# A change to a kernel

A Trainium2 kernel in Tile. Each change is traced through the code before it is run; then its result is given, and at the end why.

## The inputs

From the reference program:

~~~python
D_MODEL = 1024
BATCH = 1
SEQ = 1024
DEPTH = 2
MEM_LEN = 256
EPS = 1e-6
Q_BLOCK = 128
A_HEADS = 8
A_QK_DIM = 64
A_V_DIM = 2 * A_QK_DIM
A_WIDTH = A_HEADS * A_V_DIM
B_WIDTH = D_MODEL // 2
CONV_W = 3
C_HEADS = 12
C_DIM = 128
C_WIDTH = C_HEADS * C_DIM
X_HEADS = 4
X_DIM = 128
X_WIDTH = X_HEADS * X_DIM
EVEN_MIX = A_WIDTH + B_WIDTH + X_WIDTH
ODD_MIX = C_WIDTH + X_WIDTH
EVEN_IN = 4 * A_WIDTH + 4 * B_WIDTH + 2 * X_WIDTH
ODD_IN = 4 * C_WIDTH + C_HEADS + 2 * X_WIDTH
kernel_name = "hybrid_diffattn_shortconv_fox_memxattn"
_drawn_inputs = setup_inputs
def setup_inputs(seed: int = 0) -> dict:
    key = jax.random.key(seed)
    ks = jax.random.split(key, 32)
    it = iter(range(32))
    ne = (DEPTH + 1) // 2
    no = DEPTH // 2
    def nrm(shape, scale):
        return scale * jax.random.normal(ks[next(it)], shape, jnp.float32)
    def gain(shape):
        return 1.0 + 0.02 * jax.random.normal(ks[next(it)], shape, jnp.float32)
    return {
        "x": nrm((BATCH, SEQ, D_MODEL), 1.0),
        "mem": nrm((BATCH, MEM_LEN, D_MODEL), 1.0),
        "e_norm_g": gain((ne, D_MODEL)),
        "e_w_in": nrm((ne, D_MODEL, EVEN_IN), D_MODEL ** -0.5),
        "e_w_out": nrm((ne, EVEN_MIX, D_MODEL), EVEN_MIX ** -0.5),
        "e_a_q_norm_g": gain((ne, A_QK_DIM)),
        "e_a_k_norm_g": gain((ne, A_QK_DIM)),
        "e_a_lambda": nrm((ne, 4, A_QK_DIM), 0.1),
        "e_a_out_norm_g": gain((ne, A_V_DIM)),
        "e_b_conv_w": nrm((ne, CONV_W, B_WIDTH), CONV_W ** -0.5),
        "e_b_conv_b": nrm((ne, B_WIDTH), 0.02),
        "e_x_q_norm_g": gain((ne, X_DIM)),
        "e_x_k_norm_g": gain((ne, X_DIM)),
        "e_mem_norm_g": gain((ne, D_MODEL)),
        "e_w_mem_kv": nrm((ne, D_MODEL, 2 * X_WIDTH), D_MODEL ** -0.5),
        "o_norm_g": gain((no, D_MODEL)),
        "o_w_in": nrm((no, D_MODEL, ODD_IN), D_MODEL ** -0.5),
        "o_w_out": nrm((no, ODD_MIX, D_MODEL), ODD_MIX ** -0.5),
        "o_c_q_norm_g": gain((no, C_DIM)),
        "o_c_k_norm_g": gain((no, C_DIM)),
        "o_c_forget_b": 3.0 + nrm((no, C_HEADS), 0.5),
        "o_x_q_norm_g": gain((no, X_DIM)),
        "o_x_k_norm_g": gain((no, X_DIM)),
        "o_mem_norm_g": gain((no, D_MODEL)),
        "o_w_mem_kv": nrm((no, D_MODEL, 2 * X_WIDTH), D_MODEL ** -0.5),
    }
def setup_inputs(seed=0):
    import zlib
    import numpy as np
    out = dict(_drawn_inputs(seed))
    spreads = {}
    factors = {'e_norm_g': 3.353,
     'e_a_q_norm_g': 8.0,
     'e_a_k_norm_g': 8.0,
     'e_a_out_norm_g': 8.0,
     'e_b_conv_b': 8.0,
     'e_x_q_norm_g': 8.0,
     'e_x_k_norm_g': 8.0,
     'e_mem_norm_g': 8.0,
     'o_norm_g': 8.0,
     'o_c_q_norm_g': 8.0,
     'o_c_k_norm_g': 8.0,
     'o_x_q_norm_g': 8.0,
     'o_x_k_norm_g': 8.0,
     'o_mem_norm_g': 8.0}
    for name, (base, spread) in spreads.items():
        noise = np.random.default_rng([zlib.crc32(name.encode()), seed]).standard_normal(out[name].shape)
        drawn = base * np.exp(spread * noise) if base else spread * noise
        out[name] = __import__('jax').numpy.asarray(drawn.astype(out[name].dtype))
    for name, factor in factors.items():
        out[name] = (out[name] * factor).astype(out[name].dtype)
    return out
~~~

## The kernel

This version passes the check below.

~~~python
from contextlib import ExitStack, contextmanager
import concourse.bass as bass
import concourse.tile as tile
from concourse import mybir
from concourse.masks import make_identity
F32 = mybir.dt.float32
F32R = mybir.dt.float32r
AF = mybir.ActivationFunctionType
ALU = mybir.AluOpType
AX = mybir.AxisListType
PSUM = bass.MemoryType.PSUM
DRAM = bass.MemoryType.DRAM
P = 128
T = 1024
D = 1024
KC = D // P
NB = T // P
M = 256
EPS = 1e-6
NEG = -1.0e32
LAM_INIT = 0.2
DEFER = 2
QNB = 4
HP = 8000
AP = 4000
MENG = lambda nc: (nc.vector, nc.gpsimd)
def f32(ap):
    return ap.bitcast(F32)
class Trunk:
    def __init__(self, ctx, tc, io):
        self.tc, self.nc, self.io = tc, tc.nc, io
        nc = self.nc
        self.const = ctx.enter_context(tc.tile_pool(name="const", bufs=1))
        self.up = ctx.enter_context(tc.tile_pool(name="up", bufs=1))
        self.pa = ctx.enter_context(tc.tile_pool(name="pa", bufs=1))
        self.st = ctx.enter_context(tc.tile_pool(name="st", bufs=4))
        self.ps = ctx.enter_context(tc.tile_pool(name="ps", bufs=2, space=PSUM))
        self.dr = ctx.enter_context(tc.tile_pool(name="dr", bufs=1, space=DRAM))
        self.y_dr = [self.dr.tile([16 * P, T], F32, name=f"y_dr{i}") for i in range(2)]
        self.h_dr = self.dr.tile([T, D], F32, name="h_dr")
        self.xm = [self.dr.tile([4, P, 2, M], F32, name=f"xm{i}") for i in range(2)]
        self.on_dr = self.dr.tile([8, T], F32, name="on_dr")
        self.cum_dr = self.dr.tile([12, T], F32, name="cum_dr")
        self.ident = self.const.tile([P, P], F32, name="ident")
        make_identity(nc, self.ident)
        self.ones_r = self.const.tile([P, 2], F32R, name="ones_r")
        nc.vector.tensor_scalar(out=self.ones_r, in0=self.ident[:, :2], scalar1=0.0, scalar2=1.0, op0=ALU.mult, op1=ALU.add)
        self.neghalf = self.const.tile([P, 8], F32, name="neghalf")
        nc.vector.memset(self.neghalf, -0.5)
        self.queue, self.groups = [], 0
        self.attb, self.gorder = 3, (3, 2, 1, 0)
        self.wq_n, self.e1b, self.ptb = 384, 3, 2
    def params(self):
        nc, io = self.nc, self.io
        def col(name, src, n, reps=1):
            t = self.const.tile([P, 1], F32, name=name)
            for r in range(reps):
                nc.sync.dma_start(out=t[r * n:(r + 1) * n, :], in_=src.rearrange("a n -> n a"))
            return t
        def prod(name, a, b, s):
            t = self.const.tile([P, 1], F32, name=name)
            nc.vector.tensor_tensor(out=t, in0=a, in1=b, op=ALU.mult)
            nc.vector.tensor_scalar(out=t, in0=t, scalar1=s, scalar2=None, op0=ALU.mult)
            return t
        self.g_a = prod("g_a", col("aq", io["e_a_q_norm_g"], 64, 2), col("ak", io["e_a_k_norm_g"], 64, 2), 64.0 ** -0.5)
        self.g_c = prod("g_c", col("cq", io["o_c_q_norm_g"], P), col("ck", io["o_c_k_norm_g"], P), float(P) ** -0.5)
        self.g_x = [
            prod("g_x0", col("xq0", io["e_x_q_norm_g"], P), col("xk0", io["e_x_k_norm_g"], P), float(P) ** -0.5),
            prod("g_x1", col("xq1", io["o_x_q_norm_g"], P), col("xk1", io["o_x_k_norm_g"], P), float(P) ** -0.5),
        ]
        og = col("og", io["e_a_out_norm_g"], P)
        self.g_o = self.const.tile([P, 1], F32, name="g_o")
        nc.vector.tensor_scalar(out=self.g_o, in0=og, scalar1=0.5 * (1.0 - LAM_INIT), scalar2=None, op0=ALU.mult)
        self.lam = self.const.tile([P, 1], F32, name="lam")
        self.cw = self.const.tile([P, 4, 3], F32, name="cw")
        for k in range(3):
            nc.sync.dma_start(out=self.cw[:, :, k], in_=io["e_b_conv_w"][0, k].rearrange("(g p) -> p g", p=P))
        self.cb = self.const.tile([P, 4], F32, name="cb")
        nc.sync.dma_start(out=self.cb, in_=io["e_b_conv_b"][0].rearrange("(g p) -> p g", p=P))
        self.fb = self.const.tile([P, 12], F32, name="fb")
        nc.sync.dma_start(out=self.fb, in_=io["o_c_forget_b"].broadcast_to([P, 12]))
    def later(self, groups, fn):
        self.queue.append((self.groups + groups, fn))
    def tick(self):
        self.groups += 1
        while self.queue and self.queue[0][0] <= self.groups:
            self.queue.pop(0)[1]()
    def flush(self):
        while self.queue:
            self.queue.pop(0)[1]()
    def rstd(self, ms, n):
        nc = self.nc
        v = self.st.tile([P, 8], F32, name="rs_v")
        nc.gpsimd.tensor_scalar(out=v[:, :n], in0=ms, scalar1=EPS, scalar2=None, op0=ALU.add)
        r = self.st.tile([P, 8], F32, name="rs_r")
        nc.gpsimd.tensor_tensor(out=r[:, :n], in0=v[:, :n], in1=self.neghalf[:, :n], op=ALU.pow)
        return r[:, :n]
    def split(self, hi, lo, src, lo_eng):
        nc = self.nc
        nc.scalar.activation(out=hi, in_=src, func=AF.Copy)
        lo_eng.tensor_tensor(out=lo, in0=src, in1=f32(hi), op=ALU.subtract)
    def norm_block(self, src, gb, xn, dst_hi, dst_lo):
        nc = self.nc
        ms = self.st.tile([P, 8], F32, name="nb_ms")
        nc.scalar.activation(out=xn, in_=src, func=AF.Square, scale=1.0 / 32.0, accum_out=ms[:, 0:1])
        r = self.rstd(ms[:, 0:1], 1)
        nc.vector.scalar_tensor_tensor(out=xn, in0=src, scalar=r, in1=gb, op0=ALU.mult, op1=ALU.mult)
        for j in range(2):
            tp = self.ps.tile([P, 512], F32, name="pt", tag="t", bufs=3)
            for i in range(4):
                c = 4 * j + i
                nc.tensor.transpose(tp[:, i * P:(i + 1) * P], xn[:, c * P:(c + 1) * P], self.ident)
            tv = tp.rearrange("p (c t) -> p c t", c=4)
            o = 0
            while o < 4:
                (h, n), (l, _) = dst_hi.pop(0), dst_lo.pop(0)
                self.split(h, l, tv[:, o:o + n, :], nc.vector)
                o += n
    def new_u(self):
        self.u = [[self.up.tile([P, KC, 512], F32R, name=f"u{p}{h}", tag="u", bufs=4) for h in range(2)] for p in range(2)]
    def u_blk(self, part, tb):
        return self.u[part][tb // 4][:, :, (tb % 4) * P:(tb % 4 + 1) * P]
    def u_dst(self, tb):
        return [[(self.u_blk(p, tb)[:, 4 * j:4 * j + 4, :], 4) for j in range(2)] for p in range(2)]
    def token_unit(self, w, groups, lhs_hi, lhs_lo, nblk, post, lo_eng=None, together=False):
        nc = self.nc
        n = sum(c for _, c in groups)
        wh, wl = [], []
        per = 2 if 2 * n <= 512 else 1
        for k0 in range(0, KC, per):
            raw = self.pa.tile([P, 512], F32, name="raw", tag="raw", bufs=4)[:, :per * n].rearrange("p (a c) -> p a c", a=per)
            o = 0
            for c0, cn in groups:
                nc.sync.dma_start(out=raw[:, :, o:o + cn], in_=w[k0 * P:(k0 + per) * P, c0:c0 + cn].rearrange("(a p) c -> p a c", p=P))
                o += cn
            for i in range(per):
                hi = self.p1.tile([P, self.wq_n], F32R, name="wqh", tag="wqh", bufs=8)
                lo = self.p1.tile([P, self.wq_n], F32R, name="wql", tag="wql", bufs=8)
                self.split(hi[:, :n], lo[:, :n], raw[:, i, :], lo_eng[(k0 + i) % len(lo_eng)] if lo_eng else nc.gpsimd)
                wh.append(hi[:, :n])
                wl.append(lo[:, :n])
        step = nblk if together else 1
        for t0 in range(0, nblk, step):
            blks = [(tb, self.ps.tile([P, 512], F32, name="pd", tag="ds"[tb - t0], bufs=2), lhs_hi(tb), lhs_lo(tb)) for tb in range(t0, t0 + step)]
            for k in range(KC):
                h, l = wh[k], wl[k]
                for tb, ps, ah, al in blks:
                    nc.tensor.matmul(ps[:, :n], lhsT=ah(k), rhs=h, start=(k == 0), stop=False)
                    nc.tensor.matmul(ps[:, :n], lhsT=ah(k), rhs=l, start=False, stop=False)
                    nc.tensor.matmul(ps[:, :n], lhsT=al(k), rhs=h, start=False, stop=(k == KC - 1))
            for tb, ps, _, _ in blks:
                with self.tc.high_priority(HP):
                    post(tb, ps)
            self.tick()
    def u_lhs(self, part):
        def f(tb):
            blk = self.u_blk(part, tb)
            return lambda k: blk[:, k, :]
        return f
    def feature_unit(self, w, c0, post, halves=(0, 1)):
        nc = self.nc
        wh, wl = [], []
        for j in range(2):
            raw = self.pa.tile([P, 4, P], F32, name="rawf", tag="raw", bufs=4)
            nc.sync.dma_start(out=raw, in_=w[j * 512:(j + 1) * 512, c0:c0 + P].rearrange("(k p) c -> p k c", p=P))
            wh.append(self.pa.tile([P, 4, P], F32R, name="wfh", tag="wfh", bufs=3))
            wl.append(self.pa.tile([P, 4, P], F32R, name="wfl", tag="wfl", bufs=3))
            self.split(wh[j], wl[j], raw, nc.gpsimd)
        for half in halves:
            ps = self.ps.tile([P, 512], F32, name="pd", tag="d", bufs=2)
            uh, ul = self.u[0][half], self.u[1][half]
            for k in range(KC):
                h, l = wh[k // 4][:, k % 4, :], wl[k // 4][:, k % 4, :]
                nc.tensor.matmul(ps, lhsT=h, rhs=uh[:, k, :], start=(k == 0), stop=False)
                nc.tensor.matmul(ps, lhsT=l, rhs=uh[:, k, :], start=False, stop=False)
                nc.tensor.matmul(ps, lhsT=h, rhs=ul[:, k, :], start=False, stop=(k == KC - 1))
            with self.tc.high_priority(HP):
                post(half, ps)
            self.tick()
    def gate_unit(self, w, c0):
        nc = self.nc
        gate = self.p1.tile([P, T], F32, name="gate", tag="gate", bufs=1)
        def post(half, ps):
            self.gate_half(gate[:, half * 512:(half + 1) * 512], ps)
        self.feature_unit(w, c0, post)
        return gate
    def gate_half(self, out, ps):
        nc = self.nc
        th = self.pa.tile([P, 512], F32, name="th", tag="hs", bufs=3)
        nc.scalar.activation(out=th, in_=ps, func=AF.Tanh, scale=0.5)
        nc.vector.scalar_tensor_tensor(out=out, in0=th, scalar=1.0, in1=ps, op0=ALU.add, op1=ALU.mult)
    def evac(self, ps, n):
        raw = self.p1.tile([P, self.wq_n], F32, name="qr", tag="qr", bufs=QNB)
        self.nc.scalar.activation(out=raw[:, :n], in_=ps[:, :n], func=AF.Copy)
        return raw
    def qk_norm(self, x, ng, gs):
        nc = self.nc
        sq = self.p1.tile([P, 256], F32, name="sq", tag="sq", bufs=1)
        nc.scalar.activation(out=sq, in_=x[:, :256], func=AF.Square, scale=float(gs) ** -0.5)
        ms = self.st.tile([P, 8], F32, name="qk_ms")
        nc.vector.tensor_reduce(out=ms[:, :ng], in_=sq.rearrange("p (g c) -> p g c", g=ng), axis=AX.X, op=ALU.add)
        r = self.rstd(ms[:, :ng], ng)
        v = x[:, :256].rearrange("p (g c) -> p g c", g=ng)
        nc.vector.tensor_tensor(out=v, in0=v, in1=r.unsqueeze(2).broadcast_to([P, ng, gs]), op=ALU.mult)
        return x
    def qk_transpose(self, qns, dsts, col):
        nc = self.nc
        tp = self.ps.tile([P, 512], F32, name="pt", tag="t", bufs=3)
        for s in range(2):
            for i in range(2):
                nc.tensor.transpose(tp[:, s * 256 + i * P:s * 256 + (i + 1) * P], qns[i][:, s * P:(s + 1) * P], self.ident)
        for s, (hi, lo, g) in enumerate(dsts):
            src = tp[:, s * 256:(s + 1) * 256]
            h, l = (x[col // 512][:, col % 512:col % 512 + 256] for x in (hi, lo))
            if g is None:
                self.split(h, l, src, nc.vector)
            else:
                nc.scalar.activation(out=h, in_=src, func=AF.Copy, scale=g)
                nc.vector.scalar_tensor_tensor(out=l, in0=src, scalar=g, in1=f32(h), op0=ALU.mult, op1=ALU.subtract)
    def qk_transpose_pairs(self, qns, q, k, g, col):
        nc = self.nc
        tp = self.ps.tile([P, 512], F32, name="pt", tag="t", bufs=3)
        for s in range(2):
            for i in range(2):
                nc.tensor.transpose(tp[:, s * 256 + i * P:s * 256 + (i + 1) * P], qns[i][:, s * P:(s + 1) * P], self.ident)
        q1, q2, k1, k2, kl = (x[col // 512][:, col % 512:col % 512 + 256] for x in q + k)
        top, bot = slice(0, 64), slice(64, P)
        for qt, mine, other in ((q1, top, bot), (q2, bot, top)):
            src = tp[mine, 0:256]
            nc.scalar.activation(out=qt[mine, :], in_=src, func=AF.Copy, scale=g[mine, :])
            nc.vector.scalar_tensor_tensor(out=qt[other, :], in0=src, scalar=g[mine, :], in1=f32(qt[mine, :]), op0=ALU.mult, op1=ALU.subtract)
        for kt, mine, other in ((k1, top, bot), (k2, bot, top)):
            src = tp[mine, 256:512]
            nc.scalar.activation(out=kt[mine, :], in_=src, func=AF.Copy)
            nc.scalar.activation(out=kt[other, :], in_=src, func=AF.Copy)
            nc.vector.tensor_tensor(out=kl[mine, :], in0=src, in1=f32(kt[mine, :]), op=ALU.subtract)
    def att_half(self, name):
        return self.p1.tile([P, 512], F32R, name=name, tag=name, bufs=self.attb)
    def att_tiles(self, *names):
        r = [[None, None] for _ in names]
        for half in range(2):
            for i, n in enumerate(names):
                r[i][half] = self.att_half(n)
        return r
    def mem_kv(self, layer, mem, g, w):
        nc = self.nc
        gb = self.p1.tile([P, T + 4], F32, name="mgb", tag="c1", bufs=1)[:, :D]
        nc.sync.dma_start(out=gb, in_=g.broadcast_to([P, D]))
        um = [[self.p1.tile([P, 4, M], F32R, name="um", tag=t, bufs=n) for _ in range(2)] for t, n in (("E1", self.e1b), ("E2", 2))]
        for b in range(2):
            x = self.p1.tile([P, T], F32, name="mx", tag="E1", bufs=self.e1b)
            nc.sync.dma_start(out=x, in_=mem[b * P:(b + 1) * P, :])
            xn = self.p1.tile([P, T], F32, name="mxn", tag="bias", bufs=1)
            self.norm_block(x, gb, xn, *[[(t[:, :, b * P:(b + 1) * P], 4) for t in um[i]] for i in range(2)])
        def lhs(part):
            return lambda b: (lambda k: um[part][k // 4][:, k % 4, b * P:(b + 1) * P])
        for pr in range(2):
            qns = []
            def post_k(b, ps, pr=pr, qns=qns):
                qns.append(self.qk_norm(self.evac(ps, 256), 2, P))
                if b == 1:
                    tp = self.ps.tile([P, 512], F32, name="pt", tag="t", bufs=3)
                    for s in range(2):
                        for i in range(2):
                            nc.tensor.transpose(tp[:, s * 256 + i * P:s * 256 + (i + 1) * P], qns[i][:, s * P:(s + 1) * P], self.ident)
                    kt = self.pa.tile([P, 512], F32, name="mkt", tag="hs", bufs=3)
                    nc.scalar.activation(out=kt, in_=tp, func=AF.Copy)
                    for s in range(2):
                        nc.sync.dma_start(out=self.xm[layer][2 * pr + s, :, 0, :], in_=kt[:, s * 256:(s + 1) * 256])
            self.token_unit(w, [(pr * 256, 256)], lhs(0), lhs(1), 2, post_k, MENG(nc), True)
            def post_v(b, ps, pr=pr):
                vt = self.pa.tile([P, 512], F32, name="mvt", tag="hs", bufs=3)
                nc.scalar.activation(out=vt[:, :256], in_=ps[:, :256], func=AF.Copy)
                for s in range(2):
                    nc.sync.dma_start(out=self.xm[layer][2 * pr + s, :, 1, b * P:(b + 1) * P], in_=vt[:, s * P:(s + 1) * P])
            self.token_unit(w, [(512 + pr * 256, 256)], lhs(0), lhs(1), 2, post_v, MENG(nc), True)
    @staticmethod
    def chunks(kext):
        return [(0, kext)] if kext <= 512 else [(0, 512), (512, kext)]
    def scores(self, terms, qb, c0, c1):
        nc = self.nc
        ps = self.ps.tile([P, 512], F32, name="pss", tag="s", bufs=2)
        qs = slice(qb % 4 * P, (qb % 4 + 1) * P)
        n = c1 - c0
        for i, (q, k, rows) in enumerate(terms):
            nc.tensor.matmul(ps[:, :n], lhsT=q[qb // 4][rows, qs], rhs=k[c0 // 512][rows, c0 % 512:c0 % 512 + n],
                             start=(i == 0), stop=(i == len(terms) - 1))
        return ps[:, :n]
    @staticmethod
    def terms3(q, k):
        a = slice(0, P)
        return [(q[0], k[0], a), (q[0], k[1], a), (q[1], k[0], a)]
    def biased(self, terms, qb, bias, e, mx):
        nc = self.nc
        kext = (qb + 1) * P
        prev = -3.0e38
        ch = self.chunks(kext)
        for i, (c0, c1) in enumerate(ch):
            ps = self.scores(terms, qb, c0, c1)
            if i == len(ch) - 1:
                acc = mx
            else:
                acc = self.st.tile([P, 8], F32, name="mxp")[:, 0:1]
            nc.vector.tensor_tensor_reduce(out=e[:, c0:c1], in0=ps, in1=bias[:, c0:c1], scale=1.0, scalar=prev,
                                           op0=ALU.add, op1=ALU.max, accum_out=acc)
            prev = acc
    def pv(self, g, es, vh, vl, nkb, causal):
        nc = self.nc
        o = self.ps.tile([P, 512], F32, name="po", tag="o", bufs=1)
        for j in range(nkb // 2):
            pt = self.ps.tile([P, 512], F32, name="pt", tag="t", bufs=3)
            last = causal and 2 * j + 2 == nkb
            for kk in range(2):
                kb = 2 * j + kk
                for qi in range(2):
                    if last and kk == 1 and qi == 0:
                        continue
                    off = 256 if last and kk == 1 else kk * 256 + qi * P
                    nc.tensor.transpose(pt[:, off:off + P], es[qi][:, kb * P:(kb + 1) * P], self.ident)
            w = 384 if last else 512
            ph = self.p1.tile([P, 512], F32R, name="pth", tag="pth", bufs=self.ptb)
            pl = self.p1.tile([P, 512], F32R, name="ptl", tag="ptl", bufs=self.ptb)
            self.split(ph[:, :w], pl[:, :w], pt[:, :w], nc.vector)
            for kk in range(2):
                kb = 2 * j + kk
                if last and kk == 1:
                    src, dst = slice(256, 384), slice(128, 256)
                else:
                    src, dst = slice(kk * 256, (kk + 1) * 256), slice(0, 256)
                end = kb == nkb - 1
                nc.tensor.matmul(o[:, dst], lhsT=vh(kb), rhs=ph[:, src], start=(kb == 0), stop=False)
                nc.tensor.matmul(o[:, dst], lhsT=vl(kb), rhs=ph[:, src], start=False, stop=False)
                nc.tensor.matmul(o[:, dst], lhsT=vh(kb), rhs=pl[:, src], start=False, stop=end)
        return o[:, :256]
    def emit_y(self, layer, chunk, g, y):
        self.nc.sync.dma_start(out=self.y_dr[layer][chunk * P:(chunk + 1) * P, g * 256:(g + 1) * 256], in_=y)
    def gated_y(self, layer, chunk, g, o, gate):
        y = self.pa.tile([P, 256], F32, name="y", tag="y", bufs=2)
        self.nc.vector.scalar_tensor_tensor(out=y, in0=o, scalar=0.5, in1=gate[:, g * 256:(g + 1) * 256], op0=ALU.mult, op1=ALU.mult)
        self.emit_y(layer, chunk, g, y)
    def qkv_unit(self, w, cols, ng, gs, g, extra=None, pairs=False):
        nc = self.nc
        qh, ql, kh, kl, vh, vl = self.att_tiles("qh", "ql", "kh", "kl", "vh", "vl")
        kd = self.att_tiles("kd")[0] if pairs else None
        qns = []
        def post(tb, ps):
            raw = self.evac(ps, 384 if extra is None else 396)
            qns.append(self.qk_norm(raw, ng, gs))
            vs = slice(tb % 4 * P, (tb % 4 + 1) * P)
            self.split(vh[tb // 4][:, vs], vl[tb // 4][:, vs], raw[:, 256:384], nc.gpsimd)
            if extra is not None:
                extra[1](tb, raw)
            if tb % 2:
                if pairs:
                    self.later(DEFER, lambda: self.qk_transpose_pairs(qns[tb - 1:tb + 1], (qh, ql), (kh, kd, kl), g, (tb - 1) * P))
                else:
                    self.later(DEFER, lambda: self.qk_transpose(qns[tb - 1:tb + 1], [(qh, ql, g), (kh, kl, None)], (tb - 1) * P))
        groups = [(c, P) for c in cols]
        if extra is not None:
            groups.append(extra[0])
        self.token_unit(w, groups, self.u_lhs(0), self.u_lhs(1), NB, post)
        return (qh, ql), (kh, kd, kl) if pairs else (kh, kl), *[(lambda kb, v=v: v[kb // 4][:, kb % 4 * P:(kb % 4 + 1) * P]) for v in (vh, vl)]
    def lam_setup(self):
        nc, io = self.nc, self.io
        lp = self.pa.tile([P, 512], F32, name="lp", tag="hs", bufs=3)[:, :256].rearrange("p (b c) -> p b c", b=4)
        nc.sync.dma_start(out=lp, in_=io["e_a_lambda"].rearrange("a b c -> a (b c)").broadcast_to([P, 256]).rearrange("p (b c) -> p b c", b=4))
        lpm = self.pa.tile([P, 512], F32, name="lpm", tag="hs", bufs=3)[:, :128].rearrange("p (b c) -> p b c", b=2)
        nc.vector.tensor_tensor(out=lpm, in0=lp[:, 0::2, :], in1=lp[:, 1::2, :], op=ALU.mult)
        ls = self.st.tile([P, 8], F32, name="lsl")[:, :2]
        nc.vector.tensor_reduce(out=ls, in_=lpm, axis=AX.X, op=ALU.add)
        nc.scalar.activation(out=ls, in_=ls, func=AF.Exp)
        nc.vector.tensor_tensor(out=self.lam, in0=ls[:, 0:1], in1=ls[:, 1:2], op=ALU.subtract)
        nc.vector.tensor_scalar(out=self.lam, in0=self.lam, scalar1=LAM_INIT, scalar2=None, op0=ALU.add)
    def diff_head(self, h, w, between=None):
        qt, kt, vh, vl = self.qkv_unit(w, [h * P, 1024 + h * P, 2048 + h * P], 4, 64, self.g_a, pairs=True)
        top, bot, full = slice(0, 64), slice(64, P), slice(0, P)
        maps = ([(qt[0], kt[0], full), (qt[0], kt[2], top)], [(qt[1], kt[1], full), (qt[1], kt[2], bot)])
        gate = self.gate_unit(w, 3072 + h * P)
        self.flush()
        if between is not None:
            between()
        with self.tc.high_priority(AP):
            self.diff_attend(h, maps, vh, vl, gate)
    def diff_attend(self, h, maps, vh, vl, gate):
        nc = self.nc
        bias = self.bias
        nc.vector.tensor_scalar(out=bias, in0=bias, scalar1=0.5, scalar2=None, op0=ALU.mult)
        ms = self.st.tile([P, 8], F32, name="on_ms")
        for g in self.gorder:
            es = []
            for qb in (2 * g, 2 * g + 1):
                kext = (qb + 1) * P
                e1 = self.p1.tile([P, T], F32, name="e1", tag="E1", bufs=self.e1b)
                e2 = self.p1.tile([P, T], F32, name="e2", tag="E2", bufs=2)
                mx = self.st.tile([P, 8], F32, name="mx")
                win = bias[:, (NB - 1 - qb) * P:]
                self.biased(maps[0], qb, win, e1, mx[:, 0:1])
                self.biased(maps[1], qb, win, e2, mx[:, 1:2])
                nm = self.st.tile([P, 8], F32, name="nm")
                nc.vector.tensor_scalar(out=nm[:, :2], in0=mx[:, :2], scalar1=-1.0, scalar2=None, op0=ALU.mult)
                ls = self.st.tile([P, 8], F32, name="ls")
                for m, e in enumerate((e1, e2)):
                    nc.scalar.activation(out=e[:, :kext], in_=e[:, :kext], func=AF.Exp, bias=nm[:, m:m + 1], accum_out=ls[:, m:m + 1])
                rl = self.st.tile([P, 8], F32, name="rl")
                nc.vector.reciprocal(out=rl[:, :2], in_=ls[:, :2])
                nc.vector.tensor_tensor(out=rl[:, 2:3], in0=rl[:, 1:2], in1=self.lam, op=ALU.mult)
                nc.gpsimd.tensor_tensor(out=e2[:, :kext], in0=e2[:, :kext], in1=rl[:, 2:3].broadcast_to([P, kext]), op=ALU.mult)
                nc.vector.scalar_tensor_tensor(out=e1[:, :kext], in0=e1[:, :kext], scalar=rl[:, 0:1], in1=e2[:, :kext], op0=ALU.mult, op1=ALU.subtract)
                es.append(e1)
            o = self.pv(g, es, vh, vl, 2 * g + 2, True)
            gs = slice(g * 256, (g + 1) * 256)
            y = self.pa.tile([P, 256], F32, name="y", tag="y", bufs=2)
            nc.vector.scalar_tensor_tensor(out=y, in0=o, scalar=self.g_o, in1=gate[:, gs], op0=ALU.mult, op1=ALU.mult)
            self.emit_y(0, h, g, y)
            sq = self.pa.tile([P, 256], F32, name="osq", tag="y", bufs=2)
            nc.scalar.activation(out=sq, in_=o, func=AF.Square)
            sh = self.p1.tile([P, 512], F32R, name="sqh", tag="pth", bufs=self.ptb)[:, :256]
            sl = self.p1.tile([P, 512], F32R, name="sql", tag="ptl", bufs=self.ptb)[:, :256]
            self.split(sh, sl, sq, nc.gpsimd)
            sp = self.ps.tile([P, 512], F32, name="psm", tag="o", bufs=1)
            for i in range(2):
                nc.tensor.matmul(sp[:, 2 * i:2 * i + 2], lhsT=sh[:, i * P:(i + 1) * P], rhs=self.ones_r, start=True, stop=False)
                nc.tensor.matmul(sp[:, 2 * i:2 * i + 2], lhsT=sl[:, i * P:(i + 1) * P], rhs=self.ones_r, start=False, stop=True)
            nc.vector.tensor_scalar(out=ms[:, 2 * g:2 * g + 2], in0=sp[:, 0:4:2], scalar1=1.0 / P, scalar2=EPS, op0=ALU.mult, op1=ALU.add)
        rr = self.st.tile([P, 8], F32, name="onr")
        nc.gpsimd.tensor_tensor(out=rr, in0=ms, in1=self.neghalf, op=ALU.pow)
        nc.sync.dma_start(out=self.on_dr[h].rearrange("(b p) -> p b", p=P), in_=rr)
    def conv_group(self, g, w):
        nc = self.nc
        ch = self.p1.tile([P, T + 4], F32, name="ch", tag="c1", bufs=1)
        nc.vector.memset(ch[:, 0:2], 0.0)
        def post_h(half, ps):
            nc.scalar.activation(out=ch[:, 2 + half * 512:2 + (half + 1) * 512], in_=ps, func=AF.Copy)
        self.feature_unit(w, 4096 + g * P, post_h)
        def post_c(half, ps):
            s = ch[:, 2 + half * 512:2 + (half + 1) * 512]
            nc.vector.tensor_tensor(out=s, in0=s, in1=ps, op=ALU.mult)
        self.feature_unit(w, 4608 + g * P, post_c)
        yield
        def post_b(half, ps):
            o = half * 512
            c = self.pa.tile([P, 512], F32, name="cv", tag="hs", bufs=3)
            nc.vector.tensor_scalar(out=c, in0=ch[:, o + 2:o + 514], scalar1=self.cw[:, g, 2:3], scalar2=self.cb[:, g:g + 1], op0=ALU.mult, op1=ALU.add)
            nc.vector.scalar_tensor_tensor(out=c, in0=ch[:, o + 1:o + 513], scalar=self.cw[:, g, 1:2], in1=c, op0=ALU.mult, op1=ALU.add)
            nc.vector.scalar_tensor_tensor(out=c, in0=ch[:, o:o + 512], scalar=self.cw[:, g, 0:1], in1=c, op0=ALU.mult, op1=ALU.add)
            nc.vector.tensor_tensor(out=ch[:, o + 2:o + 514], in0=c, in1=ps, op=ALU.mult)
        self.feature_unit(w, 5120 + g * P, post_b, halves=(1, 0))
        def post_z(half, ps):
            z = self.pa.tile([P, 512], F32, name="zz", tag="hs", bufs=3)
            self.gate_half(z, ps)
            for i in range(2):
                y = self.pa.tile([P, 256], F32, name="y", tag="y", bufs=2)
                q = 2 * half + i
                nc.vector.scalar_tensor_tensor(out=y, in0=ch[:, 2 + q * 256:2 + (q + 1) * 256], scalar=0.5, in1=z[:, i * 256:(i + 1) * 256], op0=ALU.mult, op1=ALU.mult)
                self.emit_y(0, 8 + g, q, y)
        self.feature_unit(w, 5632 + g * P, post_z)
        yield
    def x_pair(self, layer, pr, w, cq, cz):
        nc = self.nc
        q0h, q0l, q1h, q1l = self.att_tiles("qh", "ql", "kh", "kl")
        qns = []
        g = self.g_x[layer]
        def post(tb, ps):
            qns.append(self.qk_norm(self.evac(ps, 256), 2, P))
            if tb % 2:
                self.later(DEFER, lambda: self.qk_transpose(qns[tb - 1:tb + 1], [(q0h, q0l, g), (q1h, q1l, g)], (tb - 1) * P))
        self.token_unit(w, [(cq + pr * 256, 256)], self.u_lhs(0), self.u_lhs(1), NB, post)
        for s, q in enumerate(((q0h, q0l), (q1h, q1l))):
            head = 2 * pr + s
            xh, xl = self.att_half("vh"), self.att_half("vl")
            xr = self.pa.tile([P, 512], F32, name="xr", tag="hs", bufs=3)
            nc.sync.dma_start(out=xr, in_=self.xm[layer][head].rearrange("p a m -> p (a m)"))
            self.split(xh, xl, xr, nc.gpsimd)
            gate = self.gate_unit(w, cz + head * P)
            self.flush()
            k = ([xh], [xl])
            vh, vl = [(lambda kb, v=v: v[:, M + kb * P:M + (kb + 1) * P]) for v in (xh, xl)]
            with self.tc.high_priority(AP):
                self.x_attend(layer, head, q, k, vh, vl, gate)
    def x_attend(self, layer, head, q, k, vh, vl, gate):
        nc = self.nc
        for g4 in range(4):
            es = []
            for qb in (2 * g4, 2 * g4 + 1):
                ps = self.scores(self.terms3(q, k), qb, 0, M)
                e = self.p1.tile([P, T], F32, name="ex", tag="E1", bufs=self.e1b)[:, :M]
                nm = self.st.tile([P, 8], F32, name="nm")
                nc.vector.tensor_reduce(out=nm[:, 0:1], in_=ps, axis=AX.X, op=ALU.max, negate=True)
                ls = self.st.tile([P, 8], F32, name="ls")
                nc.scalar.activation(out=e, in_=ps, func=AF.Exp, bias=nm[:, 0:1], accum_out=ls[:, 0:1])
                rl = self.st.tile([P, 8], F32, name="rl")
                nc.vector.reciprocal(out=rl[:, 0:1], in_=ls[:, 0:1])
                nc.vector.tensor_scalar(out=e, in0=e, scalar1=rl[:, 0:1], scalar2=None, op0=ALU.mult)
                es.append(e)
            o = self.pv(g4, es, vh, vl, 2, False)
            self.gated_y(layer, 12 + head, g4, o, gate)
    def forget_gates(self, fl):
        nc = self.nc
        def small(name):
            return self.p1.tile([P, NB, 12], F32, name=name)
        e, w, d, l = small("fg_e"), small("fg_w"), small("fg_d"), small("fg_l")
        nc.scalar.activation(out=e, in_=fl, func=AF.Abs)
        nc.scalar.activation(out=e, in_=e, func=AF.Exp, scale=-1.0)
        nc.vector.tensor_scalar(out=w, in0=e, scalar1=1.0, scalar2=None, op0=ALU.add)
        nc.vector.tensor_scalar(out=d, in0=w, scalar1=-1.0, scalar2=None, op0=ALU.add)
        nc.vector.tensor_tensor(out=d, in0=e, in1=d, op=ALU.subtract)
        nc.scalar.activation(out=l, in_=w, func=AF.Ln)
        nc.vector.reciprocal(out=w, in_=w)
        nc.vector.tensor_tensor(out=d, in0=d, in1=w, op=ALU.mult)
        nc.vector.tensor_tensor(out=l, in0=l, in1=d, op=ALU.add)
        nc.vector.scalar_tensor_tensor(out=l, in0=fl, scalar=0.0, in1=l, op0=ALU.min, op1=ALU.subtract)
        nc.vector.tensor_scalar(out=l, in0=l, scalar1=-1.0, scalar2=None, op0=ALU.mult)
        nl = self.p1.tile([P, T], F32, name="fg_nl", tag="E2", bufs=2)
        on = self.p1.tile([P, T], F32, name="fg_on", tag="E2", bufs=2)
        cm = self.p1.tile([P, T], F32, name="fg_cm", tag="E1", bufs=self.e1b)
        nc.vector.memset(on[:12, :T], 1.0)
        for j in range(2):
            tp = self.ps.tile([P, 512], F32, name="pt", tag="t", bufs=3)
            for i in range(4):
                nc.tensor.transpose(tp[:12, i * P:(i + 1) * P], l[:, 4 * j + i, :], self.ident)
            nc.vector.tensor_copy(out=nl[:12, j * 512:(j + 1) * 512], in_=tp[:12, :])
        nc.vector.tensor_tensor_scan(out=cm[:12, :T], data0=on[:12, :T], data1=nl[:12, :T], initial=0.0, op0=ALU.mult, op1=ALU.add)
        nc.sync.dma_start(out=self.cum_dr, in_=cm[:12, :T])
        tp = self.ps.tile([P, 512], F32, name="pt", tag="t", bufs=3)
        for tb in range(NB):
            nc.tensor.transpose(tp[:, tb * 12:(tb + 1) * 12], cm[:12, tb * P:(tb + 1) * P], self.ident[:12, :12])
        nc.vector.tensor_copy(out=self.cqn, in_=tp[:, :96].rearrange("p (b h) -> p b h", b=NB))
    def fox_head(self, h, w):
        nc = self.nc
        extra = None
        if h == 0:
            fl = self.p1.tile([P, NB, 12], F32, name="fl")
            def post_f(tb, ps):
                nc.vector.tensor_tensor(out=fl[:, tb, :], in0=ps[:, 384:396], in1=self.fb, op=ALU.add)
            extra = ((6144, 12), post_f)
        q, k, vh, vl = self.qkv_unit(w, [h * P, 1536 + h * P, 3072 + h * P], 2, P, self.g_c, extra)
        if h == 0:
            self.forget_gates(fl)
        gate = self.gate_unit(w, 4608 + h * P)
        self.flush()
        ck = self.p1.tile([P, T], F32, name="ck", tag="bias", bufs=1)
        nc.sync.dma_start(out=ck, in_=self.cum_dr[h:h + 1, :].broadcast_to([P, T]))
        with self.tc.high_priority(AP):
            self.fox_attend(h, q, k, vh, vl, ck, gate)
    def fox_attend(self, h, q, k, vh, vl, ck, gate):
        nc = self.nc
        for g in self.gorder:
            es = []
            for qb in (2 * g, 2 * g + 1):
                kext = (qb + 1) * P
                b = self.p1.tile([P, T], F32, name="fbias", tag="E2", bufs=2)
                nc.gpsimd.tensor_tensor(out=b[:, :kext], in0=ck[:, :kext], in1=self.cqn[:, qb, h:h + 1].broadcast_to([P, kext]), op=ALU.subtract)
                nc.gpsimd.affine_select(out=b[:, kext - P:kext], in_=b[:, kext - P:kext], pattern=[[-1, P]], compare_op=ALU.is_ge,
                                        fill=NEG, base=0, channel_multiplier=1)
                e = self.p1.tile([P, T], F32, name="e1", tag="E1", bufs=self.e1b)
                mx = self.st.tile([P, 8], F32, name="mx")
                self.biased(self.terms3(q, k), qb, b, e, mx[:, 0:1])
                nm = self.st.tile([P, 8], F32, name="nm")
                nc.vector.tensor_scalar(out=nm[:, :1], in0=mx[:, :1], scalar1=-1.0, scalar2=None, op0=ALU.mult)
                ls = self.st.tile([P, 8], F32, name="ls")
                nc.scalar.activation(out=e[:, :kext], in_=e[:, :kext], func=AF.Exp, bias=nm[:, 0:1], accum_out=ls[:, 0:1])
                rl = self.st.tile([P, 8], F32, name="rl")
                nc.vector.reciprocal(out=rl[:, 0:1], in_=ls[:, 0:1])
                nc.vector.tensor_scalar(out=e[:, :kext], in0=e[:, :kext], scalar1=rl[:, 0:1], scalar2=None, op0=ALU.mult)
                es.append(e)
            o = self.pv(g, es, vh, vl, 2 * g + 2, True)
            self.gated_y(1, h, g, o, gate)
    def out_weights(self, w, half, tiles, chunks):
        nc = self.nc
        for c in chunks:
            raw = self.pa.tile([P, 512], F32, name="wraw", tag="raw", bufs=4)
            nc.sync.dma_start(out=raw, in_=w[c * P:(c + 1) * P, half * 512:(half + 1) * 512])
            self.split(tiles(0, c), tiles(1, c), raw, nc.vector if c % 2 else nc.gpsimd)
    def out_block(self, layer, tb, half, tiles, res, dst):
        nc = self.nc
        ts = slice(tb * P, (tb + 1) * P)
        ps = self.ps.tile([P, 512], F32, name="pd", tag="d", bufs=2)
        rs = self.pa.tile([P, 512], F32, name="rs", tag="hs", bufs=3)
        nc.sync.dma_start(out=rs, in_=res[ts, half * 512:(half + 1) * 512])
        for j in range(4):
            yr = self.pa.tile([P, 4, P], F32, name="yr2", tag="raw", bufs=4)
            nc.sync.dma_start(out=yr, in_=self.y_dr[layer][j * 512:(j + 1) * 512, ts].rearrange("(c p) t -> p c t", p=P))
            if layer == 0 and j < 2:
                rn = self.pa.tile([P, 4, P], F32, name="rn", tag="raw", bufs=4)
                nc.sync.dma_start(out=rn, in_=self.on_dr[4 * j:4 * j + 4, ts].unsqueeze(0).broadcast_to([P, 4, P]))
                nc.vector.tensor_tensor(out=yr, in0=yr, in1=rn, op=ALU.mult)
            yh = self.pa.tile([P, 4, P], F32R, name="yh2", tag="wfh", bufs=3)
            yl = self.pa.tile([P, 4, P], F32R, name="yl2", tag="wfl", bufs=3)
            self.split(yh, yl, yr, nc.vector)
            for i in range(4):
                c = 4 * j + i
                h, l = tiles(0, c), tiles(1, c)
                nc.tensor.matmul(ps, lhsT=yh[:, i, :], rhs=h, start=(c == 0), stop=False)
                nc.tensor.matmul(ps, lhsT=yh[:, i, :], rhs=l, start=False, stop=False)
                nc.tensor.matmul(ps, lhsT=yl[:, i, :], rhs=h, start=False, stop=(c == 15))
        nc.vector.tensor_tensor(out=dst, in0=ps, in1=rs, op=ALU.add)
    def out_proj(self, layer, w, res, dst, g_next):
        nc, tc = self.nc, self.tc
        with tc.tile_pool(name=f"p2_{layer}", bufs=1, reuse_waits="tile") as p2:
            self.new_u()
            u = self.u
            w0 = lambda part, c: u[part][c // 8][:, c % 8, :]
            ws = [[p2.tile([P, 512], F32R, name=f"wo{p}_{c}") for c in range(16)] for p in range(2)]
            w1 = lambda part, c: ws[part][c]
            self.out_weights(w, 0, w0, range(16))
            for tb in range(NB):
                ob = self.pa.tile([P, 512], F32, name="ob", tag="hs", bufs=3)
                self.out_block(layer, tb, 0, w0, res, ob)
                nc.sync.dma_start(out=dst[tb * P:(tb + 1) * P, :512], in_=ob)
                self.out_weights(w, 1, w1, range(2 * tb, 2 * tb + 2))
            if g_next is not None:
                gb = p2.tile([P, D], F32, name="gb2")
                nc.sync.dma_start(out=gb, in_=g_next.broadcast_to([P, D]))
                self.new_u()
            for tb in range(NB):
                ts = slice(tb * P, (tb + 1) * P)
                hb = p2.tile([P, D], F32, name="hb", bufs=2)
                self.out_block(layer, tb, 1, w1, res, hb[:, 512:])
                nc.sync.dma_start(out=dst[ts, 512:], in_=hb[:, 512:])
                if g_next is not None:
                    nc.sync.dma_start(out=hb[:, :512], in_=dst[ts, :512])
                    xn = p2.tile([P, D], F32, name="xn2", bufs=2)
                    self.norm_block(hb, gb, xn, *self.u_dst(tb))
    def run(self, out):
        nc, tc, io = self.nc, self.tc, self.io
        mem = io["mem"][0]
        with tc.tile_pool(name="p1_0", bufs=1) as self.p1:
            gb = self.p1.tile([P, T], F32, name="gb", tag="bias", bufs=1)
            nc.sync.dma_start(out=gb, in_=io["e_norm_g"].broadcast_to([P, D]))
            self.new_u()
            for tb in range(NB):
                x = self.p1.tile([P, T], F32, name="x", tag="E1", bufs=self.e1b)
                nc.sync.dma_start(out=x[:, :D], in_=io["x"][0, tb * P:(tb + 1) * P, :])
                xn = self.p1.tile([P, T], F32, name="xn", tag="E2", bufs=2)
                self.norm_block(x[:, :D], gb, xn[:, :D], *self.u_dst(tb))
            self.params()
            self.lam_setup()
            w = io["e_w_in"][0]
            def first():
                self.mem_kv(0, mem, io["e_mem_norm_g"], io["e_w_mem_kv"][0])
                self.mem_kv(1, mem, io["o_mem_norm_g"], io["o_w_mem_kv"][0])
                self.bias = self.p1.tile([P, T], F32, name="abias", tag="bias", bufs=1)
                nc.gpsimd.iota(self.bias, pattern=[[1, T]], base=-(NB - 1) * P, channel_multiplier=-1, allow_small_or_imprecise_dtypes=True)
                nc.gpsimd.affine_select(out=self.bias, in_=self.bias, pattern=[[-1, T]], compare_op=ALU.is_ge, fill=NEG,
                                        base=(NB - 1) * P, channel_multiplier=1)
            for h in range(8):
                self.diff_head(h, w, first if h == 0 else None)
                if h % 2 == 0:
                    conv = self.conv_group(h // 2, w)
                next(conv)
            for pr in range(2):
                self.x_pair(0, pr, w, 6144, 6656)
        self.out_proj(0, io["e_w_out"][0], io["x"][0], self.h_dr, io["o_norm_g"])
        with tc.tile_pool(name="p1_1", bufs=1, reuse_waits="tile") as self.p1:
            self.wq_n, self.e1b, self.ptb = 396, 3, 3
            w = io["o_w_in"][0]
            self.cqn = self.p1.tile([P, NB, 12], F32, name="cqn")
            for h in range(12):
                self.fox_head(h, w)
            for pr in range(2):
                self.x_pair(1, pr, w, 6156, 6668)
        self.out_proj(1, io["o_w_out"][0], self.h_dr, out, None)
_INS = ['x', 'mem', 'e_norm_g', 'e_w_in', 'e_w_out', 'e_a_q_norm_g', 'e_a_k_norm_g', 'e_a_lambda',
        'e_a_out_norm_g', 'e_b_conv_w', 'e_b_conv_b', 'e_x_q_norm_g', 'e_x_k_norm_g', 'e_mem_norm_g',
        'e_w_mem_kv', 'o_norm_g', 'o_w_in', 'o_w_out', 'o_c_q_norm_g', 'o_c_k_norm_g', 'o_c_forget_b',
        'o_x_q_norm_g', 'o_x_k_norm_g', 'o_mem_norm_g', 'o_w_mem_kv']
def build(tc, io, out):
    with ExitStack() as ctx:
        Trunk(ctx, tc, io).run(out)
def kernel(**inputs):
    import numpy as _np
    import concourse.bacc as _bacc
    import concourse.tile as _tile
    from concourse import mybir as _mybir
    from concourse.bass_utils import run_bass_kernel_spmd as _run
    nc = _bacc.Bacc("TRN2", target_bir_lowering=False, num_devices=1)
    arrays, io = {}, {}
    for name in _INS:
        a = _np.ascontiguousarray(inputs[name])
        arrays[f"in_{name}_dram"] = a
        io[name] = nc.dram_tensor(f"in_{name}_dram", a.shape, _mybir.dt.from_np(a.dtype), kind="ExternalInput").ap()
    out = nc.dram_tensor("out_0_dram", (1, T, D), F32, kind="ExternalOutput").ap()
    with _tile.TileContext(nc, schedule_with_timeline_sim=True) as tc:
        build(tc, io, out[0])
    r = _run(nc, [arrays], core_ids=[0])
    return r.results[0]["out_0_dram"]
~~~

## The check

Each version is built for the chip and then run in the instruction-level simulator with its race detector on. The run must end, and the outputs must be finite and agree with the reference within bounds. A version can fail by a data race, a semaphore race, a deadlock, NaN or inf, wrong values, a read of memory that it has not written, or a refusal by the build. The simulator fills memory that was never written with NaN and refuses most reads of bytes that still belong to an earlier tile. Tile gives a tile its slot at its first write; tiles of one tag take their slots in the order in which the code first writes them, while other ready work may be reordered; a deadlock over slots is found when the kernel is built.

## Change 1, to the kernel above

~~~diff
--- before.py
+++ after.py
@@ -122,7 +122,7 @@
         return self.u[part][tb // 4][:, :, (tb % 4) * P:(tb % 4 + 1) * P]
     def u_dst(self, tb):
         return [[(self.u_blk(p, tb)[:, 4 * j:4 * j + 4, :], 4) for j in range(2)] for p in range(2)]
-    def token_unit(self, w, groups, lhs_hi, lhs_lo, nblk, post, lo_eng=None, together=False):
+    def token_unit(self, w, groups, lhs_hi, lhs_lo, nblk, post, lo_eng=None, together=False, mid=None):
         nc = self.nc
         n = sum(c for _, c in groups)
         wh, wl = [], []
@@ -141,6 +141,8 @@
                 wl.append(lo[:, :n])
         step = nblk if together else 1
         for t0 in range(0, nblk, step):
+            if mid is not None and t0 == nblk // 2:
+                mid()
             blks = [(tb, self.ps.tile([P, 512], F32, name="pd", tag="ds"[tb - t0], bufs=2), lhs_hi(tb), lhs_lo(tb)) for tb in range(t0, t0 + step)]
             for k in range(KC):
                 h, l = wh[k], wl[k]
@@ -338,7 +340,7 @@
         y = self.pa.tile([P, 256], F32, name="y", tag="y", bufs=2)
         self.nc.vector.scalar_tensor_tensor(out=y, in0=o, scalar=0.5, in1=gate[:, g * 256:(g + 1) * 256], op0=ALU.mult, op1=ALU.mult)
         self.emit_y(layer, chunk, g, y)
-    def qkv_unit(self, w, cols, ng, gs, g, extra=None, pairs=False):
+    def qkv_unit(self, w, cols, ng, gs, g, extra=None, pairs=False, mid=None):
         nc = self.nc
         qh, ql, kh, kl, vh, vl = self.att_tiles("qh", "ql", "kh", "kl", "vh", "vl")
         kd = self.att_tiles("kd")[0] if pairs else None
@@ -358,7 +360,7 @@
         groups = [(c, P) for c in cols]
         if extra is not None:
             groups.append(extra[0])
-        self.token_unit(w, groups, self.u_lhs(0), self.u_lhs(1), NB, post)
+        self.token_unit(w, groups, self.u_lhs(0), self.u_lhs(1), NB, post, mid=mid)
         return (qh, ql), (kh, kd, kl) if pairs else (kh, kl), *[(lambda kb, v=v: v[kb // 4][:, kb % 4 * P:(kb % 4 + 1) * P]) for v in (vh, vl)]
     def lam_setup(self):
         nc, io = self.nc, self.io
@@ -371,8 +373,8 @@
         nc.scalar.activation(out=ls, in_=ls, func=AF.Exp)
         nc.vector.tensor_tensor(out=self.lam, in0=ls[:, 0:1], in1=ls[:, 1:2], op=ALU.subtract)
         nc.vector.tensor_scalar(out=self.lam, in0=self.lam, scalar1=LAM_INIT, scalar2=None, op0=ALU.add)
-    def diff_head(self, h, w, between=None):
-        qt, kt, vh, vl = self.qkv_unit(w, [h * P, 1024 + h * P, 2048 + h * P], 4, 64, self.g_a, pairs=True)
+    def diff_head(self, h, w, mid=None, between=None):
+        qt, kt, vh, vl = self.qkv_unit(w, [h * P, 1024 + h * P, 2048 + h * P], 4, 64, self.g_a, pairs=True, mid=mid)
         top, bot, full = slice(0, 64), slice(64, P), slice(0, P)
         maps = ([(qt[0], kt[0], full), (qt[0], kt[2], top)], [(qt[1], kt[1], full), (qt[1], kt[2], bot)])
         gate = self.gate_unit(w, 3072 + h * P)
@@ -643,11 +645,12 @@
                 nc.gpsimd.iota(self.bias, pattern=[[1, T]], base=-(NB - 1) * P, channel_multiplier=-1, allow_small_or_imprecise_dtypes=True)
                 nc.gpsimd.affine_select(out=self.bias, in_=self.bias, pattern=[[-1, T]], compare_op=ALU.is_ge, fill=NEG,
                                         base=(NB - 1) * P, channel_multiplier=1)
+            conv = []
             for h in range(8):
-                self.diff_head(h, w, first if h == 0 else None)
                 if h % 2 == 0:
-                    conv = self.conv_group(h // 2, w)
-                next(conv)
+                    conv.append(self.conv_group(h // 2, w))
+                step = (lambda: next(conv[-1]))
+                self.diff_head(h, w, step, first if h == 0 else None)
             for pr in range(2):
                 self.x_pair(0, pr, w, 6144, 6656)
         self.out_proj(0, io["e_w_out"][0], io["x"][0], self.h_dr, io["o_norm_g"])
~~~

### Trace

1. Hunks in order.
- `token_unit` gains `mid=None`.
- In its `t0` loop, `mid()` is called when `t0 == nblk // 2`, before that trip's PSUM tile is made.
- `qkv_unit` gains `mid` and passes it to `token_unit`.
- `diff_head` becomes `(h, w, mid=None, between=None)` and forwards `mid`.
- `run` keeps a list `conv`, appends a generator on even heads, and passes `step` as `mid`; the old `next(conv)` after each head goes away. The conv code touches `p1` tag "c1" (bufs=1), `pa` tags "raw", "wfh", "wfl", "hs", "y", and PSUM tag "d" (bufs=2).

2. Names and arguments. The call is `self.diff_head(h, w, step, first if h == 0 else None)`, so the third position is `mid` and the fourth is `between`, matching the new signature. `step` reads `conv[-1]` when it is called, which is inside the same trip of `h`, so the late-bound list gives the right generator. Head 0 appends group 0 and runs its first part; head 1 appends nothing and runs its second part; heads 6 and 7 do group 3. Each generator yields twice and is advanced twice, so no `StopIteration` is raised. Eight calls cover four groups.

3. When does `mid` fire? `qkv_unit` has nblk = NB = 8 and step = 1, so t0 runs 0..7 and `mid` fires once, at t0 = 4. The `mem_kv` and `x_pair` calls of `token_unit` leave `mid` as None.

4. Do the weights in flight survive? At t0 = 4 the unit holds eight `wqh` and eight `wql` tiles with bufs=8. `feature_unit` takes "wfh" and "wfl" from `pa` and "raw" from `pa`. The raw tiles of `token_unit` have all had their readers (the splits) written before the loop. No tag of the held weights is asked for inside `mid`.

5. Could PSUM tag "d" lock inside `mid`? Trips t0 = 0..3 have each ended with `post(tb, ps)`, whose last reader of `ps` is `evac` (and no `extra` exists in diff heads). The conv tiles therefore queue behind tiles whose readers are already written. The t0 = 4 tile is created after `mid()` returns. This closes on the placement of the call above `blks = ...`.

6. Deferred work. `feature_unit` calls `self.tick()`, so inside `mid` `groups` advances four times. Entry (tb = 1) was queued with groups + 2 during `post`, before that trip's tick, and fires after tb = 2. Entry (tb = 3) fires on the second tick counted from its own, which is now the first conv tick. At that point `qns` holds four items and `qns[2:4]` is complete; `tb` is the parameter of that `post` call, so each lambda has its own value. The "qr" tag with QNB = 4 is relieved earlier than before, not later. No fault there.

7. Now the lifetime of `ch`. In `conv_group`: `ch = self.p1.tile([P, T + 4], F32, name="ch", tag="c1", bufs=1)`. Its first write is `nc.vector.memset(ch[:, 0:2], 0.0)`, in the first part. The first part also writes it in `post_h` and multiplies it in `post_c`, then yields. The second part reads it in `post_b` (`in0=ch[:, o + 2:o + 514]`), rewrites it, and reads it again in `post_z`. So the single "c1" slot is owned from the middle of one head until the second part ends, in the middle of the next head.

8. Who else uses "c1" between those points? `mem_kv` does: `gb = self.p1.tile([P, T + 4], F32, name="mgb", tag="c1", bufs=1)[:, :D]`, in the same pool `p1_0`. It is called twice from `first`, which is head 0's `between`. Question: does `first` fall inside the life of `ch` of group 0?

Before the change the order was `diff_head(0)` with `first` inside it, then `conv_group(0)`; both `mgb` tiles had all their readers before `ch` was written. After the change the order for head 0 is: tokens 0..3, conv group 0 part one (ch takes the slot), tokens 4..7, `gate_unit`, `flush`, `between()` → `mem_kv(0)`, `mem_kv(1)`, then `diff_attend`. Conv group 0 part two is only in head 1's `mid`. So `mgb` is asked for with `ch` still live.

9. Can the schedule escape by running part two early? The slot of `ch` is released only after all its accessors, `post_b` and `post_z` of group 0 among them. `mgb`'s first write is `nc.sync.dma_start(out=gb, in_=g.broadcast_to([P, D]))`, and it must wait for that release. `norm_block` reads `gb` in its `scalar_tensor_tensor`, so `um` waits, and so do the `mem_kv` matmuls, whose `lhs` is `um`.

Those matmuls make the first writes of PSUM tiles `tag="ds"[tb - t0]`: for block 0 that is tag "d", bufs=2. Conv part two takes its `ps` from the same tag "d", written later in the code than the four `mem_kv` "d" tiles per call. Tiles of one tag are first written in code order, so `post_b`'s "d" tile cannot be written before `mem_kv`'s "d" tiles.

The cycle: `mgb` needs `ch` released; `ch` released needs `post_b` of group 0; `post_b` needs its matmul's "d" tile; that tile needs `mem_kv`'s "d" tiles first written; those need `um`, which needs `mgb`.

10. Is there a second tie? Head 1's `qkv_unit` also sits before part two and uses "d", "wqh", "qr" and "qh", all queued behind head 0's work and `mem_kv`'s. In addition `diff_attend` of head 0 reads `self.bias`, made after `mem_kv`. Each gives another path to the same lock, none a way out. `high_priority` changes order among ready work only, and nothing here becomes ready.

11. Remaining heads. For heads 2 to 7 `ch` of the next group is written after the previous group's part two, and no `mem_kv` call comes between, so "c1" passes cleanly there. Conv's "hs" and "y" tiles are short-lived. No further fault is met.

12. Weighing. The finding of steps 8 and 9 holds on every schedule, since it rests on a one-buffer tag and the first-write order of tag "d". No instruction needs to run for it to show: slot assignment at build finds that no progress is possible. There is no stale read of `ch`, because the slot is not handed over. The forecast is a deadlock over the "c1" slot, reported when the kernel is built.

Verdict before the run: it deadlocks (chance of passing: 3 in 100).

### Result

The version deadlocked.

~~~text
DeadlockException: Deadlock detected!
Tile mgb_982 (needed by I-983, InstDMACopy from kernel.py::250) is waiting for a slot of tag 'c1' of pool 'p1_0' (bufs=1); all of that tag's slots are held by ch_586.
Tile wqh_1159 (needed by I-1161, InstActivation from kernel.py::100) is waiting for a slot of tag 'wqh' (without tag= or offset=, a tile's tag is its name) of pool 'p1_0' (bufs=8); all of that tag's slots are held by wqh_1038, wqh_1042, wqh_1048, wqh_1052, wqh_1058, wqh_1062, wqh_1068, wqh_1072.
Tile raw_1255 (needed by I-1256, InstDMACopy from kernel.py::134) is waiting for a slot of tag 'raw' (without tag= or offset=, a tile's tag is its name) of pool 'pa' (bufs=4); all of that tag's slots are held by raw_1157, raw_1167, raw_1177, raw_1187.
If the tiles on a line above must be live at the same time, raise bufs= for their tag or give some of them another tag.
  line 686, in kernel: with _tile.TileContext(nc, schedule_with_timeline_sim=True) as tc:
~~~

## Trying a fix

Step 9 found this cycle: mgb_982, written at line 250, waits on the only 'c1' slot, held by ch_586. The wqh_1159 and raw_1255 lines are work stalled behind it. A repair must finish both mem_kv calls before group 0's ch; hoisting first() preserves every mid-head convolution.

~~~diff
--- before.py
+++ after.py
@@ -646,4 +646,5 @@
                 nc.gpsimd.affine_select(out=self.bias, in_=self.bias, pattern=[[-1, T]], compare_op=ALU.is_ge, fill=NEG,
                                         base=(NB - 1) * P, channel_multiplier=1)
+            first()
             conv = []
             for h in range(8):
@@ -651,5 +652,5 @@
                     conv.append(self.conv_group(h // 2, w))
                 step = (lambda: next(conv[-1]))
-                self.diff_head(h, w, step, first if h == 0 else None)
+                self.diff_head(h, w, step)
             for pr in range(2):
                 self.x_pair(0, pr, w, 6144, 6656)
~~~

Both mgb tiles now have all their readers written before ch exists, and later groups hand 'c1' over at part two. The memory work takes E1, E2, bias and weight slots whose earlier tiles have all their readers written, and self.bias exists before the first attention. No bytes are added. The remaining risk is a fault of the interleaving itself, in the shifted ticks or shared pa slots, but every other held tile fits its buffer count. Chance of passing: 91 in 100.

The patched version passed the check.

The run confirms the order of `first()` before `ch`, and that the shifted ticks and the shared slots hold together; it was not run on a chip. The patch cures the fault for the check and keeps all eight `mid` calls. It gives up the placement of the memory work between head 0's projections and its attention. The "must" of the try is too strong: with `mgb` on tag "c1" and `mxn` on tag "bias", `mem_kv` has to stay out of the lives of the `ch` tiles and of `self.bias`, and its results in `self.xm` are first read in `x_pair`, so both calls could also follow the loop over heads, with the lines that make `self.bias` left before it. That order was not run. The `between` argument and its call in `diff_head` are now unused and can go.

## Why change 1 failed

The deciding rule comes from the code and the result: a one-slot tag stays held until its tile's last accessor, and a `yield` between two accessors does not release it. Before the change the lines were safe only by placement, as nothing in the code kept `mem_kv` out of the life of `ch`.

On a chip. The build stops while the instructions are being ordered, so no program exists and nothing reaches a chip.

The trace in hindsight. The forecast was right. Steps 7 to 9 decided it, and they hold.

Step 9 closes the cycle through PSUM tag "d", with four `mem_kv` tiles per call. The code supports that, though the message shows "wqh" and "raw" as the blocked tags beside "c1". Step 10 names "wqh" only as used by head 1, and the numbers, counted from mgb_982, put the printed waits inside `mem_kv`'s own units: the eight held "wqh" tiles are its first unit's, wqh_1159 is the first of its second unit, and raw_1255 is the first of its third. The result settles that "c1" is the held slot. The clean passage for later heads in step 11 fits the pass of the patched version; step 10's path through `self.bias` was not run by itself.

To carry over. When a generator or callback is moved so that a tile stays live across a `yield`, list every other user of that tile's tag that the code now writes between its first write and its last accessor. With `bufs=1`, one such user deadlocks the build if anything that a remaining accessor needs waits for that user, by data or by the first-write order of another tag.
